# A change to a kernel

A Trainium2 kernel in raw Bass. Each change is traced through the code before it is run; then its result is given, and at the end why.

## The inputs

From the reference program:

~~~python
D_MODEL = 1024
BATCH = 1
SEQ = 1024
DEPTH = 1
DEC_BATCH = 1
DEC_SEQ = 32
PAST_LEN = 256
CHUNK = 64
Q_BLOCK = 128
EPS = 1e-6
DA_HEADS = 4
DA_DK = 64
DA_DV = 2 * DA_DK
DA_QK = DA_HEADS * 2 * DA_DK
DA_WIDTH = DA_HEADS * DA_DV
GLA_HEADS = 4
GLA_DK = 64
GLA_DV = 128
GLA_KW = GLA_HEADS * GLA_DK
GLA_VW = GLA_HEADS * GLA_DV
GLA_GATE_RANK = 16
GLA_TAU = 16.0
IN_SIZES = (DA_QK, DA_QK, DA_WIDTH, DA_WIDTH, GLA_KW, GLA_KW, GLA_VW, GLA_VW, GLA_GATE_RANK, 2 * D_MODEL)
D_IN = sum(IN_SIZES)
kernel_name = "hybrid_diffattn_gla_streaming_step"
_drawn_inputs = setup_inputs
def setup_inputs(seed: int = 0) -> dict:
    key = jax.random.key(seed)
    ks = jax.random.split(key, 20)
    f32 = jnp.float32
    nrm = lambda k, shape, s: (jax.random.normal(k, shape, f32) * s)
    return {
        "x_prompt": nrm(ks[0], (BATCH, SEQ, D_MODEL), 1.0),
        "x_sample": nrm(ks[1], (DEC_BATCH, DEC_SEQ, D_MODEL), 1.0),
        "cache_k": nrm(ks[2], (DEPTH, DEC_BATCH, PAST_LEN, DA_HEADS, 2, DA_DK), 1.0),
        "cache_v": nrm(ks[3], (DEPTH, DEC_BATCH, PAST_LEN, DA_HEADS, DA_DV), 1.0),
        "state_gla": nrm(ks[4], (DEPTH, DEC_BATCH, GLA_HEADS, GLA_DK, GLA_DV), 1.0),
        "norm_in_g": 1.0 + nrm(ks[5], (DEPTH, D_MODEL), 0.02),
        "w_in": nrm(ks[6], (DEPTH, D_MODEL, D_IN), D_MODEL ** -0.5),
        "w_alpha_up": nrm(ks[7], (DEPTH, GLA_GATE_RANK, GLA_KW), GLA_GATE_RANK ** -0.5),
        "b_alpha": nrm(ks[8], (DEPTH, GLA_KW), 0.1),
        "lambda_q1": nrm(ks[9], (DEPTH, DA_DK), 0.1),
        "lambda_k1": nrm(ks[10], (DEPTH, DA_DK), 0.1),
        "lambda_q2": nrm(ks[11], (DEPTH, DA_DK), 0.1),
        "lambda_k2": nrm(ks[12], (DEPTH, DA_DK), 0.1),
        "da_norm_g": 1.0 + nrm(ks[13], (DEPTH, DA_DV), 0.02),
        "gla_norm_g": 1.0 + nrm(ks[14], (DEPTH, GLA_DV), 0.02),
        "w_branch_a": nrm(ks[15], (DEPTH, DA_WIDTH, D_MODEL), DA_WIDTH ** -0.5),
        "w_branch_b": nrm(ks[16], (DEPTH, GLA_VW, D_MODEL), GLA_VW ** -0.5),
        "w_out": nrm(ks[17], (DEPTH, D_MODEL, D_MODEL), D_MODEL ** -0.5),
        "norm_final_g": 1.0 + nrm(ks[18], (D_MODEL,), 0.02),
    }
def setup_inputs(seed=0):
    import zlib
    import numpy as np
    out = dict(_drawn_inputs(seed))
    spreads = {}
    factors = {'lambda_q1': 31.112,
     'lambda_k1': 45.773,
     'lambda_k2': 31.752,
     'da_norm_g': 37.558,
     'gla_norm_g': 30.898,
     'norm_final_g': 8.416,
     'lambda_q2': 8.0}
    for name, (base, spread) in spreads.items():
        noise = np.random.default_rng([zlib.crc32(name.encode()), seed]).standard_normal(out[name].shape)
        drawn = base * np.exp(spread * noise) if base else spread * noise
        out[name] = __import__('jax').numpy.asarray(drawn.astype(out[name].dtype))
    for name, factor in factors.items():
        out[name] = (out[name] * factor).astype(out[name].dtype)
    return out
~~~

## The kernel

This version passes the check below. Parts that the changes do not touch are left out, as marked.

~~~python
from contextlib import ExitStack
import numpy as np
import concourse.bass as bass
from concourse import mybir
D = 1024
SEQ, DEC, PAST = 1024, 32, 256
T = SEQ + DEC
P = 128
KD_ = D // P
TT = SEQ // P
NTT = TT + 1
TH = T // 3
H = 4
DK, DV = 64, 128
GDK, GDV = 64, 128
RANK = 16
EPS = 1e-6
SCALE = DK ** -0.5
LAM_INIT = 0.8 - 0.6
NLEV = 7
NCO = 3
NFI = NLEV - NCO
MIDL = 4
KC = T + PAST
O_DQ, O_DK, O_DV, O_DG = 0, 512, 1024, 1536
O_GQ, O_GK, O_GV, O_GG = 2048, 2304, 2560, 3072
O_GA, O_MG = 3584, 3600
BIG = -1e30
DRAIN = (2, 3, 3, 2)
A_SPLITS = {0: 0, 1: 1, 3: 2, 6: 3, 8: 4, 10: 5, 11: 6, 13: 7, 15: 8, 17: 9, 19: 10}
LATE = [("b", 0), ("b", 1), ("b", 2), ("b", 3), ("a", 0), ("a", 1), ("o", 0), ("o", 1), ("a", 2), ("o", 2), ("o", 3), ("o", 4),
        ("a", 3), ("o", 5), ("o", 6), ("o", 7)]
STEPS = H * NTT
COLS = {"ga": O_GA, "gk": O_GK, "gq": O_GQ, "gv": O_GV, "gg": O_GG, "mg": O_MG,
        "dq": O_DQ, "dk": O_DK, "dv": O_DV, "dg": O_DG}
X_ORDER = """sq0 ms0 sq1 xn0 ms1 xt0 sq2 xn1 ms2 xt1 xl0 sq3 xn2 ms3 xt2 xl1 xn3 xl2 split0 sq4 ms4 xt3 split1
 xn4 xl3 sq5 ms5 xn5 sq6 ms6 unit0,0 xt4 xt5 xl4 xn6 sq7 ms7 unit1,0 xl5 xn7 xt6 xt7 sq8 ms8 unit0,1
 xl6 xn8 xl7 xt8 unit1,1 xl8 lam unit0,2 split2 unit1,2"""
G_KEPT = 2 * 2 * 8 * P + NTT * 2 * GDV + 2 * T + 2 * P + 2 * NLEV * 64 + 3 * 2 * P + 2 * T + NTT * 2 * P + 2 * P + (NLEV + 2) * P + NLEV * 64 + 4 * GDV
REST = G_KEPT - (3 * T + KC + (NTT + 2) * DV + 3 * SEQ + 2 * TT * P + 3 * DV)
OSC = 2.0 ** -40
OCLAMP = 2.0 ** 60
LAM_BOUND = 2.0 ** 110
OINF = 2.0 ** 48
def ntok(i):
    return P if i < TT else DEC
def levels(n):
    return [l for l in range(NLEV) if (64 >> l) < n]
def groups(nt):
    return [range(b, min(b + 4, nt)) for b in range(0, nt, 4)]
def key_tiles(i):
    if i < TT:
        return [(P * k, P, k) for k in range(i + 1)]
    return [(0, DEC, TT), (DEC, P, TT + 1), (DEC + P, P, TT + 2)]
def cols_of(i):
    return (0, P * (i + 1)) if i < TT else (SEQ, DEC + PAST)
def phases():
    def heads(h):
        return [("dv", h), ("dq", h), ("dk", h), ("dg", h)]
    def mg(a, b):
        return [("mg", n) for n in range(a, b)]
# ... lines 62 to 69 left out
def projection_tiles():
    return [(k, i, COLS[k] + P * i) for part in phases().values() for k, i in part]
def unit_no(t, th):
    return 2 * th + t if t < 2 else 3 * t + th
def units_done(t):
    return unit_no(t, 2) + 1
def stage_list(tiles):
    at = {(k, i): t for t, (k, i, _) in enumerate(tiles)}
    stages = []
    later, branch, carried = [], [], []
    def whole(kind, i):
        for th in range(3):
            unit(kind, i, th)
    def flush():
        while later:
            stages.append(later.pop(0))
# ... lines 86 to 116 left out
    def shares(units, weights):
        out, done = [], 0
        for n in range(len(weights)):
            upto = round(len(units) * sum(weights[:n + 1]) / sum(weights))
            out.append(units[done:upto])
            done = upto
        return out
# ... lines 124 to 170 left out
    def step(s, units, more=()):
        def at_step(n):
            return divmod(n, NTT) if 0 <= n < STEPS else None
        now, one, two, three = (at_step(s - n) for n in range(4))
# ... lines 175 to 183 left out
        for n, u in enumerate(units):
            if u[0] == "b" and (carried or ("bsplit", u[2]) in branch):
                carried.append(u)
                continue
# ... lines 188 to 203 left out
    def load(s):
        return sum(w * len(key_tiles((s - n) % NTT)) for n, w in ((0, 2), (1, 1), (2, 2)))
    b_units = [("b", f, th) for f in range(KD_) for th in range(3)]
    last = len(b_units) - sum(DRAIN)
# ... lines 208 to 219 left out
        more = [("asplit", s - STEPS + 2)] if s >= STEPS - 2 else []
# ... lines 221 to 237 left out
def branch_pieces():
    return [(h, 0, T, NTT) for h in range(H - 1)] + [(H - 1, TH * th, TH * (th + 1), -(-TH * (th + 1) // P)) for th in range(3)]
def hybrid_kernel(nc, a, o):
    F = mybir.dt.float32
    R = mybir.dt.float32r
    ALU = mybir.AluOpType
    ACT = mybir.ActivationFunctionType
    AX = mybir.AxisListType
    tiles = projection_tiles()
    stages = stage_list(tiles)
    NP_ = len(tiles)
# ... lines 249 to 251 left out
    NFT = 2
    ft_at = {(k, i): t for t, (k, i, _) in enumerate(tiles)}
    bank_of, nth = {}, {}
    users, last, held = [0, 0], 1, None
# ... lines 256 to 275 left out
    def x_rows(i):
        return xp[0, P * i:P * (i + 1), :] if i < TT else xs[0, :, :]
    y_p, y_s, nk_p, nv_p, ng_p, nk_s, nv_s, ng_s = o
    tanh_dram = nc.dram_tensor("merge_tanh_scratch", (16, P, T), F, kind="Internal").ap()
    ob_dram = nc.dram_tensor("gla_branch_scratch", (P, H * T), F, kind="Internal").ap()
    ctx = ExitStack()
    with ctx:
        def sem(name):
            return ctx.enter_context(nc.semaphore(name))
        def keep(name, shape, dt=F):
            return ctx.enter_context(nc.sbuf_tensor(name, shape, dt))
# ... lines 287 to 295 left out
        FT = [keep(f"feature_stage{s}", [P, T]) for s in range(NFT)]
        inner = ExitStack()
        OAB = inner.enter_context(nc.sbuf_tensor("branch_out", [P, H, T], F))
        inner.close()
        BLA = keep("da_branch_lo", [P, H, T], R)
# ... lines 301 to 303 left out
        def region(build):
            inner = ExitStack()
            got = build(lambda name, shape, dt=F: inner.enter_context(nc.sbuf_tensor(name, shape, dt)))
            inner.close()
            return got
        def region_a(kind):
            inner = ExitStack()
            def al(name, shape, dt=R):
                return inner.enter_context(nc.sbuf_tensor(name, shape, dt))
            if kind == "x":
                got = (al("x_hi", [P, KD_, T]), al("x_lo", [P, KD_, T]))
            elif kind == "gla_branch":
                got = (al("mix_b", [P, KD_, T], F), al("gla_branch_hi", [P, H, T]), al("gla_branch_lo", [P, H, T]))
            else:
                got = (al("mixed_hi", [P, KD_, T]), al("w_out_hi1", [P, KD_, 512]), al("w_out_lo1", [P, KD_, 512]))
            return inner, got
# ... lines 320 to 327 left out
        g = region(lambda al: dict(
            E=[al(f"decays{s}", [P, 8, P]) for s in range(2)], QE=[al(f"q_decayed{s}", [P, 8, P]) for s in range(2)],
            GV=al("gla_v", [P, NTT, 2 * GDV]), GG=al("gla_gate", [P, 2, T]),
            KDT=[al(f"k_to_end{s}", [P, P]) for s in range(2)], ML=al("level_scores", [P, 2, NFI, 64]), REST0=al("recurrent_pad0", [P, 2 * NCO * 64]),
            KSQ=al("square_junk", [P, 2, GDV]), AT=al("gla_scores", [P, 2, P]), ON=al("gla_out", [P, 2, GDV]),
            GK=al("gla_k", [P, T]), GQ=al("gla_q", [P, T]), LA=al("log_alpha", [P, NTT, 2 * P]),
            LAH=al("log_alpha_hi", [P, P], R), LAL=al("log_alpha_lo", [P, P], R),
            GM=al("running_sums", [P, 2, P], R), MK=al("level_masks", [P, NFI, 64]), CM=al("coarse_mask", [P, P]),
            BC=al("log_decay", [P, P]), REST=al("recurrent_pad", [P, NCO * 64 + (NLEV - 2) * P]),
            S=al("state", [P, 2, GDV]), SS=al("state_sample", [P, 2, GDV]),
            GA=al("gate_rank", [RANK + 1, T]), WU=al("w_alpha", [RANK + 1, 2 * P]),
            LW=al("log_alpha_work", [P, NTT * 2 * P])))
        def attention(al):
            low = dict(
                GATE=[al(f"da_gate{s}", [P, T]) for s in range(2)], Q1=al("da_q1", [P, T]), K1=al("da_k1", [P, KC]),
                V1=al("da_v1", [P, NTT + 2, DV]),
                P0=[al(f"probs0_{s}", [P, SEQ]) for s in range(2)], P1=al("probs1", [P, SEQ]),
                AT=[al(f"probsT{s}", [P, TT, P]) for s in range(2)],
                OS=al("da_out", [P, DV]), OC=al("da_out_scaled", [P, DV]), ONA=al("da_out_normed", [P, DV]))
            al("recurrent_rest", [P, REST - H * T])
            low["OBS"] = al("gla_branch_stage", [P, H, T])
            high = dict(
                Q0=al("da_q0", [P, T]), K0=al("da_k0", [P, KC]), V0=al("da_v0", [P, NTT + 2, DV]),
                CK=al("cache_k_stage", [P, 2, P]), MR=al("chunk_mask", [P, P + 64]), TM=al("tokens_stage", [P, NTT, P]))
# ... lines 352 to 354 left out
        GMF = g["LW"][:, 0:2 * P].rearrange("p (l t) -> p l t", l=2)
        LW9 = g["LW"][:, :].rearrange("p (i f) -> p i f", i=NTT)
        def final_products(al):
            got = al("mixed_lo", [P, KD_, T], R), al("w_out_hi0", [P, KD_, 512], R)
            mix0 = al("mix_work0", [P, TH])
            al("da_branch_pad", [P, G_KEPT - H * T - KD_ * T - KD_ * 512 - TH])
            got += (al("da_branch_hi", [P, H, T], R), al("w_out_lo0", [P, KD_, 512], R))
            al("gate_place", [P, 2 * P + P + 64 + NTT * P + T + KC + (NTT + 2) * DV - KD_ * 512])
            return got + ([mix0, al("mix_work1", [P, TH])],)
        MXL, WOH0, BHA, WOL0, mixw = region(final_products)
        WOH, WOL = (WOH0, WOH1), (WOL0, WOL1)
        MXS = BHA[:, :, :].rearrange("p h t -> p (h t)")[:, 0:KD_ * 2 * DEC].rearrange("p (k b t) -> p k b t", k=KD_, b=2)
        PJ = [ctx.enter_context(nc.psum_tensor(f"proj_bank{s}", [P, 512], F)) for s in range(2)]
        SC = ctx.enter_context(nc.psum_tensor("score_banks", [P, 4, 512], F))
        TB = [ctx.enter_context(nc.psum_tensor(f"turn_bank{b}", [P, 512], F)) for b in range(2)]
# ... lines 370 to 456 left out
        LATE_POOL = NP_ + 5
        NM = NP_ + KD_
        NW = NM + KD_
        pieces = branch_pieces()
        def filled(eng, st):
            eng.wait_ge(s_full[bank_of[st]], nth[st])
        def freed(eng, st):
            eng.wait_ge(s_free[bank_of[st]], nth[st])
        def psum3(bank, n, c):
            return bank[:, 0:n * c].rearrange("p (a b) -> p a b", a=n)
# ... lines 467 to 469 left out
        def store_y(sp, i):
            sp.wait_ge(s_yo, i + 1)
            dst = y_p[0, P * i:P * (i + 1), :] if i < TT else y_s[0, :, :]
            if i < TT:
                sp.dma_start(dst, OAB_rows[i % 3][0:ntok(i), :]).then_inc(s_yst[i % 3], 16)
                return
            for e in range(2):
                sp.wait_ge(s_yo, i + 1 + e)
                c = slice(512 * e, 512 * (e + 1))
                sp.dma_start(dst[:, c], OAB_rows[i % 3][0:ntok(i), c]).then_inc(s_yst[i % 3], 16)
        def raw_ready(eng, w):
            eng.wait_ge(s_raw[w % 2], sum(32 if NP_ <= v and LATE[v - NP_][0] != "o" else 16 for v in range(w % 2, w + 1, 2)))
        def halves(w):
            kind, i = LATE[w - NP_] if w >= NP_ else ("in", w)
            if kind == "o":
                c = slice(P * (i % 4), P * (i % 4 + 1))
                return WOH[i // 4][:, :, c], WOL[i // 4][:, :, c]
            slot = i % 2 if kind == "in" else (NP_ + i) % 2
            return w_hi[slot][:, :, :], w_lo[slot][:, :, :]
        def split_hi(w):
            raw_ready(act_, w)
            kind, i = LATE[w - NP_] if w >= NP_ else ("in", w)
            if kind == "in" and w >= 2 or kind == "b" and i < 2:
                act_.wait_ge(s_unit, units_done(w - 2))
            elif kind == "b":
# ... lines 495 to 505 left out
        def split_lo(w):
            dve_.wait_ge(s_whi, w + 1)
            nc.vector.tensor_tensor(halves(w)[1], raw[w % 2][:, :, :], halves(w)[0].bitcast(F),
                                    ALU.subtract).then_inc(s_wlo, 1)
        def split_lo_late(w):
            pool_.wait_ge(s_whi, w + 1)
            if w == LATE_POOL:
                pool_.wait_ge(s_wlo, w)
            nc.gpsimd.tensor_tensor(halves(w)[1], raw[w % 2][:, :, :], halves(w)[0].bitcast(F),
                                    ALU.subtract).then_inc(s_wlo, 1)
        def tok(i):
            return slice(P * i, P * i + ntok(i))
        def second(ap, l, n):
            half = 64 >> l
            return ap.rearrange("p (b two w) -> p b two w", two=2, w=half)[:, 0:n // (2 * half), 1, :]
# ... lines 521 to 523 left out
        def evac_parts(i, gr):
            if i < TT:
                return [(P, gr[0], gr[-1] + 1)]
            return [(DEC, 0, 1), (P, 1, 3)]
# ... lines 528 to 545 left out
            def load_cache_v(h):
                sp.dma_start(t_["V"][h % 2][:, NTT:NTT + 2, :], a["cache_v"][0, 0, :, h, :]
                             .rearrange("(i p) d -> p i d", p=P)).then_inc(s_cvld, 16)
            def load_x(i):
                sp.dma_start(rows[i][0:ntok(i), :], x_rows(i)).then_inc(s_xload[i], 16)
# ... lines 551 to 660 left out
        def _(act):
            def square_x(i):
                act.wait_ge(s_xload[i], 16)
                n = ntok(i)
                if i:
                    act.wait_ge(s_xss, i)
                nc.scalar.activation(FT[0][0:n, 0:D], rows[i][0:n, :], ACT.Square,
                                     accum_out=stat[0:n, i:i + 1]).then_inc(s_xss, 1)
            for st in stages:
                kind = st[0]
                b = bank_of.get(st, 0)
                turn, full, free = TB[b], s_full[b], s_free[b]
                if kind == "sq":
                    square_x(st[1])
# ... lines 675 to 687 left out
                elif kind == "unit" and st[3] == 1:
                    t, th = st[1], st[2]
                    tk, i, _ = tiles[t]
                    u = unit_no(t, th)
                    cols = slice(TH * th, TH * (th + 1))
                    bank = PJ[u % 2][:, 0:TH]
                    if th == 0 and t in ft_no and ft_no[t] >= NFT:
# ... lines 695 to 731 left out
                elif kind == "la":
                    LW = LW9
# ... lines 734 to 740 left out
                elif kind == "la2":
                    LW = LW9
                    act.wait_ge(s_ab, 2)
                    for n, i in ((P, slice(0, TT)), (DEC, slice(TT, NTT))):
                        nc.scalar.activation(LW[0:n, i, :], LW[0:n, i, :], ACT.Exp, scale=-1.0).then_inc(s_ln, 1)
                elif kind == "la3":
                    LW = LW9
                    act.wait_ge(s_ln, 2)
                    for n, i in ((P, slice(0, TT)), (DEC, slice(TT, NTT))):
                        nc.scalar.activation(LW[0:n, i, :], LW[0:n, i, :], ACT.Ln, bias=1.0).then_inc(s_ln, 1)
                    act.wait_ge(s_laset, 1)
                    nc.scalar.activation(g["LAH"][:, :], g["LA"][:, 0, 0:P], ACT.Copy).then_inc(s_lahi, 1)
                elif kind == "tokens":
# ... lines 754 to 764 left out
                    k = len(gr)
                    dst = g["GV"][0:r, gr[0]:gr[0] + k, GDV * (i % 2):GDV * (i % 2) + GDV] if tk == "gv" \
                        else (t_["TM"] if tk == "dk" else t_["V"][i % 2])[0:r, gr[0]:gr[0] + k, :]
                    nc.scalar.activation(dst, psum3(turn, k, P)[0:r, :, :], ACT.Copy).then_inc(free, 1)
                elif kind == "gE":
# ... lines 770 to 772 left out
                    E = g["E"][k % 2]
# ... lines 774 to 777 left out
                    nc.scalar.activation(E[:, NLEV, 0:n], turn[:, 2 * P:2 * P + n], ACT.Exp).then_inc(s_gx, 1)
                    nc.scalar.activation(g["KDT"][k % 2][0:n, :], turn[0:n, 0:P], ACT.Exp).then_inc(s_kx, 1)
                    if k + 1 < 2 * NTT:
                        j2, c2 = divmod(k + 1, NTT)
                        n2 = ntok(c2)
                        nc.scalar.activation(g["LAH"][0:n2, :], g["LA"][0:n2, c2, P * j2:P * j2 + P],
                                             ACT.Copy).then_inc(s_lahi, 1)
                    for p, L in enumerate((slice(levels(n)[0], MIDL), slice(MIDL, NLEV))):
                        act.wait_ge(s_gd, 2 * k + p + 1)
                        nc.scalar.activation(E[:, L, 0:n], E[:, L, 0:n], ACT.Abs).then_inc(s_gabs, 1)
                        act.wait_ge(s_gabs, 2 * k + p + 1)
                        nc.scalar.activation(E[:, L, 0:n], E[:, L, 0:n], ACT.Exp, scale=-1.0).then_inc(s_gx, 1)
                elif kind == "gO":
                    n = ntok(st[2])
                    filled(act, st)
                    if st[1] or st[2]:
                        act.wait_ge(s_gss, 2 * (NTT * st[1] + st[2]))
                    for e in range(2):
                        nc.scalar.activation(g["KSQ"][0:n, e, :], turn[0:n, GDV * e:GDV * (e + 1)], ACT.Square,
                                             accum_out=stat[0:n, 42 + e:43 + e]).then_inc(s_gss, 1)
                elif kind == "bsplit":
                    cols = slice(TH * st[1], TH * (st[1] + 1))
                    act.wait_ge(s_unit, unit_no(NP_ - 1, st[1]) + 1)
                    act.wait_ge(s_obld, 16)
# ... lines 802 to 905 left out
        def _(dve):
            chain = [0]
            def link(ins):
                chain[0] += 1
                ins.then_inc(s_dwork, 1)
                dve.wait_ge(s_dwork, chain[0])
# ... lines 912 to 915 left out
            def mean_square(i):
                n = ntok(i)
                dve.wait_ge(s_xss, i + 1)
                if i >= 2:
                    dve.wait_ge(s_xrs, i - 1)
                nc.vector.tensor_scalar(stat[0:n, 16 + i % 2:17 + i % 2], stat[0:n, i:i + 1], 1.0 / D, EPS,
                                        ALU.mult, ALU.add).then_inc(s_xms, 1)
            u_last = 3 * KD_
            def mixed_lo(v):
                f, th = divmod(v, 3)
                cols = slice(TH * th, TH * (th + 1))
                dve.wait_ge(s_mxh, v + 1)
                nc.vector.tensor_tensor(MXL[:, f, cols], mixw[v % 2][:, :], MXH[:, f, cols].bitcast(F),
                                        ALU.subtract).then_inc(s_mxl, 1)
            for st in stages:
                kind = st[0]
                b = bank_of.get(st, 0)
                turn, full, free = TB[b], s_full[b], s_free[b]
                if kind == "ms":
                    mean_square(st[1])
# ... lines 936 to 943 left out
                elif kind == "xl":
                    i = st[1]
                    n = ntok(i)
                    for e in range(2):
                        b = 2 * i + e
                        dve.wait_ge(s_xh, b + 1)
                        src = SC[:, b % 4, :].rearrange("p (k t) -> p k t", k=4)[:, :, 0:n]
                        d = (slice(None), slice(4 * e, 4 * e + 4), tok(i))
                        nc.vector.tensor_tensor(XL[d], src, XH[d].bitcast(F), ALU.subtract).then_inc(s_xl, 1)
                elif kind == "lam":
# ... lines 954 to 973 left out
                elif kind == "la":
                    LA, LW = g["LA"], LW9
# ... lines 976 to 980 left out
                elif kind == "la3":
                    LA, LW = g["LA"], LW9
                    freed(dve, ("la",))
                    dve.wait_ge(s_z, 1)
                    dve.wait_ge(s_ln, 4)
                    for n, i in ((DEC, slice(TT, NTT)), (P, slice(0, TT))):
                        last = nc.vector.scalar_tensor_tensor(
                            out=LA[0:n, i, :].rearrange("p i f -> p (i f)"), in0=LW[0:n, i, :].rearrange("p i f -> p (i f)"),
# ... lines 989 to 993 left out
                elif kind == "gN":
                    j, c = st[1], st[2]
                    k, n = NTT * j + c, ntok(c)
                    dve.wait_ge(s_grs, k + 1)
                    nc.vector.tensor_tensor(g["ON"][0:n, :, :], psum3(TB[bank_of["gO", j, c]], 2, GDV)[0:n, :, :],
                                            stat[0:n, 46:48].unsqueeze(2).broadcast_to([n, 2, GDV]),
                                            ALU.mult).then_inc(s_free[bank_of["gO", j, c]], 1)
                elif kind == "gE":
                    j, c = st[1], st[2]
                    k, n = NTT * j + c, ntok(c)
                    E = g["E"][k % 2]
                    dve.wait_ge(s_kx, k + 1)
                    nc.vector.tensor_tensor(g["KDT"][k % 2][0:n, :], g["KDT"][k % 2][0:n, :], turn[0:n, P:2 * P],
                                            ALU.mult).then_inc(free, 1)
                    if k + 1 < 2 * NTT:
# ... lines 1009 to 1013 left out
                    for p, (l0, l1) in enumerate(((levels(n)[0], MIDL), (MIDL, NLEV))):
# ... lines 1015 to 1017 left out
                        if p == 0:
                            nc.vector.tensor_copy(stat[:, 40 + k % 2:41 + k % 2], E[:, NLEV, n - 1:n])
                        link(nc.vector.tensor_tensor(g["QE"][k % 2][:, l0:lq, 0:n], E[:, l0:lq, 0:n],
                                                     q_now.broadcast_to([P, lq - l0, n]), ALU.mult))
                        nc.vector.tensor_tensor(E[:, l0:l1, 0:n], E[:, l0:l1, 0:n],
                                                k_now.broadcast_to([P, l1 - l0, n]), ALU.mult).then_inc(s_qk, 1)
                elif kind == "gL":
# ... lines 1025 to 1027 left out
                    L = slice(ls[0], NFI)
                    ML, AT = g["ML"], g["AT"]
# ... lines 1030 to 1055 left out
                elif kind == "gO":
# ... lines 1057 to 1062 left out
                    S = g["S"] if c < TT else g["SS"]
                    bs = bank_of["gS", j, c]
                    for e in range(2):
                        r = slice(64 * e, 64 * e + 64)
                        up = TB[bs][r, GDV * e:GDV * (e + 1)]
                        if c == 0:
                            last = nc.vector.tensor_copy(S[r, e, :], up)
# ... lines 1070 to 1073 left out
                    dve.wait_ge(s_gss, 2 * (k + 1))
                    nc.vector.tensor_scalar(stat[0:n, 44:46], stat[0:n, 42:44], 1.0 / GDV, EPS,
                                            ALU.mult, ALU.add).then_inc(s_gms, 1)
                elif kind == "gT":
# ... lines 1078 to 1083 left out
                elif kind == "bsplit":
                    cols = slice(TH * st[1], TH * (st[1] + 1))
                    dve.wait_ge(s_bh, st[1] + 1)
                    nc.vector.tensor_tensor(BLB[:, :, cols], t_["OBS"][:, :, cols], BHB[:, :, cols].bitcast(F),
# ... lines 1088 to 1093 left out
                elif kind == "bunit":
                    f, th = st[1], st[2]
                    u = 3 * f + th
                    cols = slice(TH * th, TH * (th + 1))
                    dve.wait_ge(s_bunit, u + 1)
                    dve.wait_ge(s_tld[f % 3], 16 * (f // 3 + 1))
                    nc.vector.scalar_tensor_tensor(out=MB[:, f, cols], in0=gates[f % 3][:, cols], scalar=1.0, in1=PJ[u % 2][:, 0:TH],
                                                   op0=ALU.add, op1=ALU.mult).then_inc(s_bout, 1)
                elif kind == "aunit":
                    f, th = st[1], st[2]
                    v = 3 * f + th
                    cols = slice(TH * th, TH * (th + 1))
                    dve.wait_ge(s_aunit, v + 1)
                    if v == 0:
# ... lines 1108 to 1160 left out
                    nc.vector.tensor_scalar(t_["OC"][0:n, :], t_["OC"][0:n, :], -OCLAMP, None,
                                            ALU.max).then_inc(s_oc, 1)
                elif kind == "aQ":
                    h, i = st[1], st[2]
                    s, n = NTT * h + i, ntok(i)
                    dve.wait_ge(s_oss, s + 1)
                    link(nc.vector.tensor_scalar(stat[0:n, 60:61], stat[0:n, 58:59], OINF, OSC, ALU.is_lt, ALU.mult))
                    nc.vector.tensor_scalar(stat[0:n, 59:60], stat[0:n, 58:59], 1.0 / DV, EPS * OSC * OSC,
                                            ALU.mult, ALU.add).then_inc(s_oms, 1)
                elif kind == "aO":
                    h, i = st[1], st[2]
                    n = ntok(i)
                    filled(dve, st)
                    if h == 0 and i == 0:
                        dve.wait_ge(s_obst, 16)
                    nc.vector.scalar_tensor_tensor(out=OAB[:, h, tok(i)], in0=turn[:, 0:n], scalar=norm_g[:, 2:3],
                                                   in1=t_["GATE"][h % 2][:, tok(i)],
                                                   op0=ALU.mult, op1=ALU.mult).then_inc(free, 1)
            def final(i):
                n = ntok(i)
                dve.wait_ge(s_yrs, i + 1)
                width = D if i < TT else 512
                for c0 in range(0, D, width):
                    r = OAB_rows[i % 3][0:n, c0:c0 + width]
                    nc.vector.scalar_tensor_tensor(out=r, in0=r, scalar=stat[0:n, 34:35], in1=G_bc[0:n, c0:c0 + width],
                                                   op0=ALU.mult, op1=ALU.mult).then_inc(s_yo, 1)
            mixed_lo(3 * KD_ - 1)
            dve.wait_ge(s_mxl, 3 * KD_)
            nc.vector.tensor_copy(MXS[:, :, 1, :], MXL[:, :, SEQ:T].bitcast(F)).then_inc(s_mxs, 1)
            dve.wait_ge(s_gfin, 16)
            for i in range(NTT):
                n = ntok(i)
                dve.wait_ge(s_xres[i % 3], 16 * (i // 3 + 1))
                for e in range(2):
                    y = 2 * i + e
                    r = OAB_rows[i % 3][0:n, 512 * e:512 * (e + 1)]
                    dve.wait_ge(s_y, y + 1)
                    if i == TT:
                        link(nc.vector.scalar_tensor_tensor(out=r, in0=SC[n:2 * n, y % 4, :], scalar=0.5, in1=r,
                                                            op0=ALU.mult, op1=ALU.add))
                    nc.vector.scalar_tensor_tensor(out=r, in0=SC[0:n, y % 4, :], scalar=0.5, in1=r,
                                                   op0=ALU.mult, op1=ALU.add).then_inc(s_y2, 1)
                if i:
                    final(i - 1)
                dve.wait_ge(s_yss, i + 1)
                nc.vector.tensor_scalar(stat[0:n, 63:64], stat[0:n, 62:63], 1.0 / D, EPS,
                                        ALU.mult, ALU.add).then_inc(s_yms, 1)
            final(NTT - 1)
        @block.tensor
        def _(pe):
            def three(out, wh, wl, xh, xl, first, last):
                nc.tensor.matmul(out, wh, xh, start=first, stop=False)
                nc.tensor.matmul(out, wh, xl, start=False, stop=False)
                return nc.tensor.matmul(out, wl, xh, start=False, stop=last)
            for st in stages:
                kind = st[0]
                b = bank_of.get(st, 0)
                turn, full, free = TB[b], s_full[b], s_free[b]
                def take():
                    if nth[st] > 1:
                        pe.wait_ge(free, nth[st] - 1)
                if kind == "xt":
                    i = st[1]
                    n = ntok(i)
                    if i == 0:
                        pe.wait_ge(s_idle, 1)
                    for _ in range((24, 3, 3, 1)[min(i, 3)] if i < 4 else 0):
                        nc.tensor.matmul(TB[1][:, 0:P], idle[:, :], idle[:, :], start=True, stop=True)
                    if i == 0:
                        pe.wait_ge(s_ident, 16)
                    pe.wait_ge(s_xn, i + 1)
                    for e in range(2):
                        b = 2 * i + e
                        if b >= 4:
                            pe.wait_ge(s_xl, b - 3)
                        for k in range(4):
                            last = nc.tensor.transpose(SC[:, b % 4, P * k:P * k + n],
                                                       rows[i][0:n, P * (4 * e + k):P * (4 * e + k + 1)],
                                                       ident[0:n, 0:n])
                        last.then_inc(s_xt, 1)
                elif kind == "unit":
                    t, th = st[1], st[2]
                    u = unit_no(t, th)
                    cols = slice(TH * th, TH * (th + 1))
                    bank = PJ[u % 2][:, 0:TH]
                    if st[3] == 0:
                        if t < 2:
                            pe.wait_ge(s_xl, 2 * min(-(-TH * (th + 1) // P), NTT))
                        if th == 0:
                            pe.wait_ge(s_wlo, t + 1)
                        if u >= 2:
                            pe.wait_ge(s_uout, u - 1)
                    for k in range(KD_ // 2 * st[3], KD_ // 2 * (st[3] + 1)):
                        last = three(bank, w_hi[t % 2][:, k, :], w_lo[t % 2][:, k, :],
                                     XH[:, k, cols], XL[:, k, cols], k == 0, k == KD_ - 1)
                    if st[3] == 1:
                        last.then_inc(s_unit, 1)
                elif kind == "bunit":
                    f, th = st[1], st[2]
                    u = 3 * f + th
                    cols = slice(TH * th, TH * (th + 1))
                    w = NP_ + f // 2
                    pe.wait_ge(s_wlo, w + 1)
                    if u < 2:
                        pe.wait_ge(s_uout, 3 * NP_)
                    else:
                        pe.wait_ge(s_bout, u - 1)
                    pe.wait_ge(s_bl, min(u, 2) + 1)
                    for k in range(H):
                        last = three(PJ[u % 2][:, 0:TH], halves(w)[0][:, H * (f % 2) + k, :], halves(w)[1][:, H * (f % 2) + k, :],
                                     BHB[:, k, cols], BLB[:, k, cols], k == 0, k == H - 1)
                    last.then_inc(s_bunit, 1)
                elif kind == "aunit":
                    f, th = st[1], st[2]
                    v = 3 * f + th
                    cols = slice(TH * th, TH * (th + 1))
                    w = NP_ + LATE.index(("a", f // 2))
                    pe.wait_ge(s_wlo, w + 1)
                    if v < 4:
                        pe.wait_ge(s_ex, 2 * H * NTT)
                    else:
                        pe.wait_ge(s_mixa, v - 3)
                    for k in range(H):
                        if v < 3:
                            pe.wait_ge(s_al, k + 1 + (th if k == H - 1 else 0))
                        last = three(SC[:, v % 4, 0:TH], halves(w)[0][:, H * (f % 2) + k, :], halves(w)[1][:, H * (f % 2) + k, :],
                                     BHA[:, k, cols], BLA[:, k, cols], k == 0, k == H - 1)
                    last.then_inc(s_aunit, 1)
                elif kind == "la":
                    t = ft_at["ga", 0]
                    pe.wait_ge(s_uout, units_done(t))
                    pe.wait_ge(s_gconst, 80)
                    take()
                    for i in range(NTT):
                        out = SC[:, i // 2, 2 * P * (i % 2):2 * P * (i % 2 + 1)] if i < TT else turn[0:DEC, 0:2 * P]
                        last = nc.tensor.matmul(out, g["GA"][:, tok(i)], g["WU"][:, :], start=True, stop=True)
                    last.then_inc(full, 1)
                elif kind == "tokens":
                    t = st[1]
                    pe.wait_ge(s_uout, units_done(t))
                    x = t_["K"][tiles[t][1] % 2] if tiles[t][0] == "dk" else FT[ft_no[t] % NFT]
                    take()
                    for e, i in enumerate(groups(NTT)[st[2]]):
                        last = nc.tensor.transpose(turn[0:ntok(i), P * e:P * (e + 1)], x[:, tok(i)], ident[:, :])
                    last.then_inc(full, 1)
                elif kind == "gE":
                    j, c = st[1], st[2]
                    k, n = NTT * j + c, ntok(c)
                    pe.wait_ge(s_lalo, k + 1)
                    if k == 0:
                        pe.wait_ge(s_gm, 1)
                    take()
                    nc.tensor.matmul(turn[:, 2 * P:2 * P + n], g["LAH"][0:n, :], g["GM"][0:n, 0, 0:n], start=True, stop=False)
                    nc.tensor.matmul(turn[:, 2 * P:2 * P + n], g["LAL"][0:n, :], g["GM"][0:n, 0, 0:n], start=False, stop=True)
                    nc.tensor.matmul(turn[0:n, 0:P], g["GM"][0:n, 1, 0:n], g["LAH"][0:n, :], start=True, stop=False)
                    nc.tensor.matmul(turn[0:n, 0:P], g["GM"][0:n, 1, 0:n], g["LAL"][0:n, :], start=False, stop=True)
                    pe.wait_ge(s_uout, units_done(ft_at["gk", j]))
                    nc.tensor.transpose(turn[0:n, P:2 * P], g["GK"][:, tok(c)], ident[:, :]).then_inc(full, 1)
                elif kind == "gL":
                    j, c = st[1], st[2]
                    k, n = NTT * j + c, ntok(c)
                    pe.wait_ge(s_qk, 2 * (k + 1))
                    if k:
                        pe.wait_ge(s_gdiag, k)
                    else:
                        pe.wait_ge(s_z, 1)
                    keys = [(k0, min(k0 + 64, n)) for k0 in range(0, n, 64)]
                    for k0, k1 in keys:
                        for e in range(2):
                            r = slice(64 * e, 64 * e + 64)
                            last = nc.tensor.matmul(SC[k0:k1, e, 0:n], g["GK"][r, P * c + k0:P * c + k1], g["GQ"][r, tok(c)],
                                                    start=True, stop=True)
                    for l in levels(n):
                        w = 64 >> l
                        for k0 in range(0, n if l < NCO else 0, 2 * w):
                            for e in range(2):
                                r = slice(64 * e, 64 * e + 64)
                                last = nc.tensor.matmul(SC[k0:k0 + w, e, k0 + w:k0 + 2 * w], g["E"][k % 2][r, l, k0:k0 + w],
                                                        g["QE"][k % 2][r, l, k0 + w:k0 + 2 * w], start=True, stop=True)
                    last.then_inc(s_gdg, 1)
                    if k:
                        pe.wait_ge(s_gatt, k)
                    for l in levels(n):
                        for k0, k1 in keys if l >= NCO else ():
                            for e in range(2):
                                r = slice(64 * e, 64 * e + 64)
                                last = nc.tensor.matmul(SC[k0:k1, 2 + e, 64 * (l - NCO):64 * (l - NCO) + n // 2],
                                                        g["E"][k % 2][r, l, k0:k1],
                                                        second(g["QE"][k % 2][r, l, :], l, n), start=True, stop=True)
                    last.then_inc(s_gl, 1)
                elif kind == "gO":
                    j, c = st[1], st[2]
                    k, n = NTT * j + c, ntok(c)
                    take()
                    pe.wait_ge(s_gatt, k + 1)
                    S = g["S"] if c < TT else g["SS"]
                    if c == TT:
                        pe.wait_ge(s_sload, 32 * (j + 1))
                    if 0 < c < TT:
                        freed(pe, ("gS", j, c - 1))
                    if c:
                        nc.tensor.matmul(turn[0:n, 0:2 * GDV], g["QE"][k % 2][:, 7, 0:n],
                                         S[:, :, :].rearrange("p e v -> p (e v)"), start=True, stop=False)
                    for e in range(2):
                        last = nc.tensor.matmul(turn[0:n, GDV * e:GDV * (e + 1)], g["AT"][0:n, e, 0:n],
                                                g["GV"][0:n, c, GDV * e:GDV * (e + 1)],
                                                start=(c == 0), stop=(c == 0 or e == 1))
                    last.then_inc(full, 1)
                elif kind == "gS":
                    j, c = st[1], st[2]
                    k, n = NTT * j + c, ntok(c)
                    take()
                    freed(pe, ("gE", j, c))
                    nc.tensor.matmul(turn[:, 0:2 * GDV], g["KDT"][k % 2][0:n, :], g["GV"][0:n, c, :],
                                     start=True, stop=True).then_inc(full, 1)
                elif kind == "gT":
                    j, c = st[1], st[2]
                    n = ntok(c)
                    take()
                    freed(pe, ("gO", j, c))
                    for e in range(2):
                        last = nc.tensor.transpose(turn[:, n * e:n * (e + 1)], g["ON"][0:n, e, :], ident[0:n, 0:n])
                    last.then_inc(full, 1)
                elif kind == "cache":
                    h = st[1]
                    pe.wait_ge(s_ckld, 16 * (h + 1))
                    take()
                    for e in range(2):
                        last = nc.tensor.transpose(turn[:, P * e:P * (e + 1)], t_["CK"][:, e, :], ident[:, :])
                    last.then_inc(full, 1)
                elif kind == "aS":
                    h, i = st[1], st[2]
                    s, n = NTT * h + i, ntok(i)
                    c0, nk = cols_of(i)
                    if i == 0:
                        pe.wait_ge(s_uout, units_done(ft_at["dk", h]))
                    if i == TT:
                        freed(pe, ("cache", h))
                    if not s:
                        pe.wait_ge(s_mrld, 16)
                    nb = -(-nk // 512)
                    for b in range(nb):
                        w = min(512, nk - 512 * b)
                        cc = slice(c0 + 512 * b, c0 + 512 * b + w)
                        masked = i < TT and b == nb - 1
                        done = [None, None]
                        for m in range(2):
                            r = slice(64 * m, 64 * m + 64)
                            if s and b == 0:
                                pe.wait_ge(s_ex, 2 * s - 1 + m)
                            done[m] = nc.tensor.matmul(SC[0:n, 2 * m + b, 0:w], t_["Q"][h % 2][r, tok(i)],
                                                       t_["K"][h % 2][r, cc], start=True, stop=not masked)
                        for m in range(2) if masked else ():
                            r = slice(64 * m, 64 * m + 64)
                            done[m] = nc.tensor.matmul(SC[0:n, 2 * m + b, w - 64:w], t_["MR"][r, 0:P],
                                                       t_["MR"][r, P:P + 64], start=False, stop=True)
                    for m in range(2):
                        done[m].then_inc(s_sc, 1)
                elif kind == "aX":
                    h, i, q = st[1], st[2], st[3]
                    s, n = NTT * h + i, ntok(i)
                    kt = key_tiles(i)
                    gr = groups(len(kt))[q]
                    pe.wait_ge(s_a, s + 1)
                    take()
                    for e in gr:
                        c0, w, _ = kt[e]
                        last = nc.tensor.transpose(psum3(turn, 4, P)[0:w, e - gr[0], 0:n],
                                                   t_["P0"][s % 2][0:n, c0:c0 + w], ident[0:n, 0:n])
                    last.then_inc(full, 1)
                elif kind == "aV":
                    h, i = st[1], st[2]
                    s, n = NTT * h + i, ntok(i)
                    kt = key_tiles(i)
                    for q in range(len(groups(len(kt)))):
                        freed(pe, ("aX", h, i, q))
                    if i == 0:
                        freed(pe, ("tokens", ft_at["dv", h], 2))
                    if i == TT:
                        pe.wait_ge(s_cvld, 16 * (h + 1))
                    take()
                    for e, (_, w, vt) in enumerate(kt):
                        last = nc.tensor.matmul(turn[0:n, 0:DV], t_["AT"][s % 2][0:w, e, 0:n], t_["V"][h % 2][0:w, vt, :],
                                                start=e == 0, stop=e == len(kt) - 1)
                    last.then_inc(full, 1)
                elif kind == "aO":
                    h, i = st[1], st[2]
                    s, n = NTT * h + i, ntok(i)
                    pe.wait_ge(s_ona, s + 1)
                    take()
                    nc.tensor.transpose(turn[:, 0:n], t_["ONA"][0:n, :], ident[0:n, 0:n]).then_inc(full, 1)
            for i in range(NTT):
                n = ntok(i)
                for e in range(2):
                    y = 2 * i + e
                    if y >= 4:
                        pe.wait_ge(s_y2, y - 3)
                    else:
                        pe.wait_ge(s_mixa, 3 * KD_ - 3 + y)
                    if i == 0:
                        pe.wait_ge(s_wlo, NP_ + LATE.index(("o", 4 * e + 3)) + 1)
                    if i == TT:
                        pe.wait_ge(s_mxs, 2)
                    for k in range(KD_):
                        pe.wait_ge(s_mxl, 3 * k + 1 + min((P * i + n - 1) // TH, 2))
                        if i == TT:
                            both = MXS[:, k, :, :].rearrange("p b t -> p (b t)")
                            out = SC[0:2 * n, y % 4, :]
                            nc.tensor.matmul(out, both, WOH[e][:, k, :], start=k == 0, stop=False)
                            last = nc.tensor.matmul(out, both, WOL[e][:, k, :], start=False, stop=k == KD_ - 1)
                            continue
                        last = three(SC[0:n, y % 4, :], MXH[:, k, tok(i)], MXL[:, k, tok(i)],
                                     WOH[e][:, k, :], WOL[e][:, k, :], k == 0, k == KD_ - 1)
                    last.then_inc(s_y, 1)
_INS = ["x_prompt", "x_sample", "cache_k", "cache_v", "state_gla", "norm_in_g", "w_in", "w_alpha_up", "b_alpha",
        "lambda_q1", "lambda_k1", "lambda_q2", "lambda_k2", "da_norm_g", "gla_norm_g",
        "w_branch_a", "w_branch_b", "w_out", "norm_final_g"]
_OUTS = [(1, SEQ, D), (1, DEC, D), (1, 1, SEQ, H, 2, DK), (1, 1, SEQ, H, DV), (1, 1, H, GDK, GDV),
         (1, 1, DEC, H, 2, DK), (1, 1, DEC, H, DV), (1, 1, H, GDK, GDV)]
def constants():
    s, t = np.arange(P)[:, None], np.arange(P)[None, :]
    sums = np.stack([s <= t, s > t], axis=1).astype(np.float32)
    masks = np.zeros((P, NFI, 64), np.float32)
    coarse = np.eye(P, dtype=np.float32)
    for l in range(NLEV):
        half = 64 >> l
        if l < NCO:
            coarse[(s // (2 * half) == t // (2 * half)) & (s % (2 * half) < half) & (t % (2 * half) >= half)] = 1.0
        else:
            c = np.arange(64)[None, :]
            masks[:, l - NCO, :] = (s // (2 * half) == c // half) & (s % (2 * half) < half)
    chunk = np.zeros((P, P + 64), np.float32)
    for r in (0, 64):
        chunk[r, 0:64] = 1.0
        chunk[r, P:] = BIG
    return {"c_ident": np.eye(P, dtype=np.float32), "c_levels": sums, "c_level_masks": masks, "c_coarse_mask": coarse, "c_chunk_mask": chunk}
def kernel(**inputs):
    import concourse.bacc as _bacc
    from concourse.bass_utils import run_bass_kernel_spmd as _run
    nc = _bacc.Bacc("TRN2", target_bir_lowering=False, num_devices=1)
    arrays, aps = {}, {}
    for name, arr in [(n, np.ascontiguousarray(inputs[n])) for n in _INS] + list(constants().items()):
        arrays[f"in_{name}"] = arr
        aps[name] = nc.dram_tensor(f"in_{name}", arr.shape, mybir.dt.from_np(arr.dtype), kind="ExternalInput").ap()
    outs = [nc.dram_tensor(f"out_{i}", s, mybir.dt.float32, kind="ExternalOutput").ap() for i, s in enumerate(_OUTS)]
    hybrid_kernel(nc, aps, outs)
    r = _run(nc, [arrays], core_ids=[0])
    return tuple(r.results[0][f"out_{i}"] for i in range(len(_OUTS)))
~~~

## The check

Each version is built for the chip and then run in the instruction-level simulator with its race detector on. The run must end, and the outputs must be finite and agree with the reference within bounds. A version can fail by a data race, a semaphore race, a deadlock, NaN or inf, wrong values, a read of memory that it has not written, or a refusal by the build. The simulator fills memory that was never written with NaN and refuses most reads of bytes that still belong to an earlier tile.

## Change 1, to the kernel above

~~~diff
--- before.py
+++ after.py
@@ -1358,21 +1358,25 @@
                         pe.wait_ge(s_sload, 32 * (j + 1))
                     if 0 < c < TT:
                         freed(pe, ("gS", j, c - 1))
-                    if c:
-                        nc.tensor.matmul(turn[0:n, 0:2 * GDV], g["QE"][k % 2][:, 7, 0:n],
-                                         S[:, :, :].rearrange("p e v -> p (e v)"), start=True, stop=False)
+                    for e in range(2 if c else 0):
+                        r = slice(64 * e, 64 * e + 64)
+                        nc.tensor.matmul(turn[0:n, GDV * e:GDV * (e + 1)], g["QE"][k % 2][r, 7, 0:n], S[r, e, :],
+                                         start=True, stop=False)
                     for e in range(2):
                         last = nc.tensor.matmul(turn[0:n, GDV * e:GDV * (e + 1)], g["AT"][0:n, e, 0:n],
                                                 g["GV"][0:n, c, GDV * e:GDV * (e + 1)],
-                                                start=(c == 0), stop=(c == 0 or e == 1))
+                                                start=(c == 0), stop=True)
                     last.then_inc(full, 1)
                 elif kind == "gS":
                     j, c = st[1], st[2]
                     k, n = NTT * j + c, ntok(c)
                     take()
                     freed(pe, ("gE", j, c))
-                    nc.tensor.matmul(turn[:, 0:2 * GDV], g["KDT"][k % 2][0:n, :], g["GV"][0:n, c, :],
-                                     start=True, stop=True).then_inc(full, 1)
+                    for e in range(2):
+                        last = nc.tensor.matmul(turn[64 * e:64 * e + 64, GDV * e:GDV * (e + 1)],
+                                                g["KDT"][k % 2][0:n, 64 * e:64 * e + 64],
+                                                g["GV"][0:n, c, GDV * e:GDV * (e + 1)], start=True, stop=True)
+                    last.then_inc(full, 1)
                 elif kind == "gT":
                     j, c = st[1], st[2]
                     n = ntok(c)
~~~

### Trace

1. The diff, in order.
   - `gO`, state product: for c > 0, one matmul with K = 128 into `turn[0:n, 0:256]` becomes two with K = 64. These read rows `r` of `QE[k % 2]` and `S[r, e, :]`, write columns 0:128 and 128:256 of the same bank, and both have `start=True, stop=False`.
   - `gO`, scores product: `stop` becomes True for both e. `start=(c == 0)` stays.
   - `gS`: one matmul with M = 128, N = 256 becomes two with M = 64, N = 128. They write the blocks `turn[0:64, 0:128]` and `turn[64:128, 128:256]`, and the increment of `full` moves to the second.

2. Operand legality in `gO`. For j=0, c=1, k=1, n=128: e=0 has stationary `QE[1][0:64, 7, 0:128]`, moving `S[0:64, 0, :]` and output `turn[0:128, 0:128]`. e=1 has rows 64:128 on both inputs and columns 128:256. Contraction partitions agree (64 and 64), the starts are 0 and 64, and each output is 128 fp32 wide inside a 2 KiB bank. With c=8, n=32, S is `SS` and the output is `turn[0:32, ...]`. Shapes and placement are legal.

3. Are the reads in `gO` still ordered after their writers? The waits `s_gatt >= k + 1`, `s_sload >= 32 * (j + 1)` for c == TT, and `freed(pe, ("gS", j, c - 1))` for 0 < c < TT all stand before the new loop and are unchanged. The rows read are a subset of what the old matmul read: `S[r, e, :]` is the diagonal block that the vector code writes through `nc.vector.tensor_copy(S[r, e, :], up)` at c == 0. No new byte is read. That suspicion closes on the narrower footprint behind the same waits.

4. Is the new algebra right, bits aside? The old product summed over 128 rows and wanted the off-diagonal blocks of S to contribute zero. The new product sums head e over its own 64 rows only. The intended value in columns 128e:128e+128 is q_e·S_e plus the scores times V_e, so the mathematics agrees.

5. `gS` by hand. At j=0, c=0, n=128: e=0 reads `KDT[0][0:128, 0:64]` and `GV[0:128, 0, 0:128]` and writes partitions 0:64. e=1 reads columns 64:128 and V columns 128:256 and writes partitions 64:128. At c=8, n=32, both have K = 32 and the same output blocks.
   - Does the second `start=True` harm the first? The first writes quadrants 0 and 1, the second quadrants 2 and 3. The Trainium skill (PSUM) has a first matmul clear bits over the bank times the quadrants it writes, so the two regions are disjoint. Neither group accumulates later either.
   - Are these two column tiles allowed in one bank together? That page allows different column tiles on disjoint partitions of one bank. Both have the same contraction rows, so they are not different row tiles.

6. Who reads the `gS` bank? The printed reader is `up = TB[bs][r, GDV * e:GDV * (e + 1)]` with `r = slice(64 * e, 64 * e + 64)`, exactly the two blocks now written. The off-diagonal blocks are no longer written, and this line never names them. Lines 1070 to 1073, which hold the update for c > 0, are left out; the printed `up` is formed before them and covers the diagonal.
   - The single increment of `full` sits on the e=1 matmul. The TensorE page states that matmuls start and complete in program order, so it covers e=0 too. The count stays one per stage, as `nth` expects, and `take()` and `freed(pe, ("gE", j, c))` stay in front of both. The `gS` hunk is sound.

7. Increment count in `gO`: `last` is still the scores matmul for e=1, so `last.then_inc(full, 1)` gives one increment per stage. The added matmuls carry none. No waiter's value changes, so neither a deadlock nor a semaphore race follows.

8. Written-bits in `gO`, first at c == 0. No state product is issued (`range(0)`). Scores e=0: start=True, columns 0:128, stop. Scores e=1: start=True, columns 128:256; it clears the bits of columns 0:128, but nothing adds there afterwards. Data survive the clear, so the tile is right.

9. The same for c=1, n=128. Does the second state product disturb the first group, which is still open?
   - State e=0, start=True: clears the bank on quadrants 0 to 3, writes q_0·S_0 in columns 0:128, bits of 0:128 set.
   - State e=1, start=True: clears the bits of the whole 2 KiB bank on the same four quadrants, columns 0:128 included. Writes q_1·S_1 in 128:256, bits of 128:256 set. Columns 0:128 keep data with bits clear.
   - Scores e=0, start=False: bits of 0:128 are clear, so the product overwrites. q_0·S_0 is lost.
   - Scores e=1, start=False: bits of 128:256 are set, so it adds. Head e=1 is right.
   
   The old code had one start over all 256 columns, followed by two adds. The change opens two groups in one bank and quadrant, which is the case the PSUM page says ends in an overwrite with no error.

10. A middle and the last trip. At c=4 the four quadrants behave the same. At c=8, n=32, both outputs touch quadrant 0 only, and the second start clears the first's bits there as well, so the sample's contribution from `state_gla` disappears for the even head of each pair. With j = 0 and 1, half of the four recurrent heads lose the carried state in every chunk but the first.

11. Does the loss reach an output? `gN` multiplies `psum3(TB[bank_of["gO", j, c]], 2, GDV)` by the inverse norm into `ON`, and the branch product then feeds `y`. The lost term is the whole history before the chunk. For the first tokens of a chunk it holds most of the sum, and the norm rescales but does not restore it. `gla_norm_g` is multiplied by 30.898, so the branch is not faint. The values remain finite: the surviving scores product is written over finite data, and EPS is added in `gms`. The recurrent state itself comes through `gS`, so the state outputs stay right.

12. A second hazard in `gO`: the state products sit on row groups 0:64 and 64:128 and write one bank in the same quadrants. The PSUM page says that two TensorE writes from different row tiles into one bank and quadrant can collide, and software must order them. Nothing stands between the two. In `gL` and `aS` the two row halves go to different banks (`SC[.., e, ..]`, `2 * m + b`), so those lines do not have this hazard. Whether the detector flags a pair on one in-order queue cannot be read from the code.

13. Weighing. By the PSUM page's written-bits rule, the cleared bits produce wrong, finite results on a chip in every `gO` with c ≥ 1 on every schedule. The row-tile conflict depends on overlap and on whether the detector reports it, so it ranks second. `gS` is clean. The forecast is a mismatch of values in `y_p` and `y_s`, from the even head of each pair losing its carried-state term.

Verdict before the run: it gives wrong values (chance of passing: 4 in 100).

### Result

The version failed with a data race.

~~~text
PsumBankConflict: PSUM bank conflict (core 0): PE WRITE(turn_bank0) and the earlier PE WRITE(turn_bank0) both use PSUM bank 6, partitions 0-31, and nothing orders them: the earlier instruction is PE instruction #822 and engine PE is only synchronized with PE instructions through #819. PSUM collision: two Tensor Engine matmuls from different row tiles (stationary operands at SBUF partitions 0 and 64, tiling mode 64x128) write the same PSUM bank quadrant (partitions 0-127 and 0-127) without ordering. The PE array runs different row tiles of one tiling mode concurrently; on trn2 this is NRT error 1004 (PSUM_COLLISION) at 4 or more fp32 columns per matmul and silently wrong sums at 1-2 columns.
Prior Instruction I-5571 :  PE Matmult wait:S[turn_bank1_free]>=5 out=[dt.float32@turn_bank0_set:[[512, 128], [1, 128]]] in=[dt.float32@state_set:[[256, 64], [1, 128]], dt.float32@q_decayed1_set+896:[[1024, 64], [1, 128]]] start_tensor_calc=True stop_tensor_calc=False tile_size=(64, 128) tile_position=(0, 0) 
Current Instruction I-5572 :  PE Matmult out=[dt.float32@turn_bank0_set+128:[[512, 128], [1, 128]]] in=[dt.float32@state_set+16512:[[256, 64], [1, 128]], dt.float32@q_decayed1_set+66432:[[1024, 64], [1, 128]]] start_tensor_calc=True stop_tensor_calc=False tile_size=(64, 128) tile_position=(64, 0) 
~~~

## Trying a fix

Step 12 found it: instructions I-5571 and I-5572 are the `gO` state products for e=0 and e=1 at k=1, with stationary operands at SBUF partitions 0 and 64, both writing `turn_bank0`, bank 6. Step 9's cleared bits must be mended as well.

~~~diff
--- before.py
+++ after.py
@@ -1359,9 +1359,8 @@
                     if 0 < c < TT:
                         freed(pe, ("gS", j, c - 1))
-                    for e in range(2 if c else 0):
-                        r = slice(64 * e, 64 * e + 64)
-                        nc.tensor.matmul(turn[0:n, GDV * e:GDV * (e + 1)], g["QE"][k % 2][r, 7, 0:n], S[r, e, :],
-                                         start=True, stop=False)
                     for e in range(2):
+                        if c:
+                            nc.tensor.matmul(turn[0:n, GDV * e:GDV * (e + 1)], g["QE"][k % 2][:, 7, 0:n], S[:, e, :],
+                                             start=True, stop=False)
                         last = nc.tensor.matmul(turn[0:n, GDV * e:GDV * (e + 1)], g["AT"][0:n, e, 0:n],
                                                 g["GV"][0:n, c, GDV * e:GDV * (e + 1)],
~~~

Both state products now use all 128 rows, so no pair of 64-row tiles meets in one bank. Each head's scores are added before the next start clears bits, and data survive that clear. The wider read needs zero off-diagonal blocks of S and SS, as the passing kernel did. At c=8 the row count alternates between 128 and 32, a mixture `aV` already has. The split `gS` remains the smaller risk; counts are unchanged. Chance of passing: 90 in 100.

The patched version passed the check.

The run confirms that the patched version passes; it was not run on a chip. The patch cures both the row-tile pair and the cleared bits, with no added wait. It gives up the 64-row contraction but keeps per-head products and the `gS` split. The lines that set the off-diagonal blocks of S and SS to zero are left out. That they are zero is inferred from the first kernel, whose 128-row product read them too and passed. The cause's "at k=1" is inferred: `q_decayed1` shows only that k is odd. The printed lines show no other place to mend.

## Why change 1 failed

The deciding rule is in the message and in the PSUM page of the Trainium skill: two row tiles of one tiling mode may run concurrently and must not write the same bank and quadrant unordered. In-order issue on PE is not that ordering. Before the change, one state product used all 128 rows, so it had no second row tile of its tiling mode beside it.

A chip would be harmed: each matmul writes 128 fp32 columns, and the page measured error 1004 at 4 or more.

The trace in hindsight. Step 13 went wrong in the ranking. Step 12 had found the exact pair ("Nothing stands between the two") but left open "whether the detector flags a pair on one in-order queue". The check runs with its race detector on, and the comparison with the reference needs a finished run. The collision was therefore reported before any wrong value.

Step 2's "Shapes and placement are legal" tested each matmul alone (its rows, starts and output width), not the two row starts against one output bank.

The overwrite of steps 9 and 10 follows from the page's written-bits rule, but its effect on the outputs was not run. The patched version avoids it because each head's scores are added before the next head's start clears the bits. Step 11's claim that the lost term holds most of the sum for early tokens was not computed. Step 5 on `gS` agrees with the patched version, which keeps that split.

To carry over. Where matmuls use different row tiles of one tiling mode, as when a full-height contraction is split by rows, check that no two of them write the same PSUM bank and quadrant unordered. Their order on one PE queue is not enough. If they do, expect the bank conflict to be reported before any wrong value.
